# A change to a kernel

A Trainium2 kernel in Tile. Each change is traced through the code before it is run; then its result is given, and at the end why.

## The inputs

From the reference program:

~~~python
D_MODEL = 1024
BATCH = 1
SEQ = 256
DEPTH = 2
CHUNK = 64
Q_BLOCK = 128
HEAD_DIM = 64
N_HEADS_SB = 8
N_HEADS_DIFF = 4
N_HEADS_CHUNK = D_MODEL // HEAD_DIM
D_SB = N_HEADS_SB * HEAD_DIM
D_DIFF = N_HEADS_DIFF * 2 * HEAD_DIM
D_MIX = D_SB + D_DIFF
D_IN_EVEN = 3 * D_SB + 3 * D_DIFF
ROPE_THETA = 500000.0
ROT_DIM = HEAD_DIM // 4
LEFT_CHUNKS = 8
BAND = (LEFT_CHUNKS + 1) * CHUNK
REL_CLIP = 128
N_REL = 2 * REL_CLIP + 1
D_FF_DENSE = 2816
N_EXPERTS = 8
TOP_K = 2
D_FF_EXPERT = 3584
RMS_EPS = 1e-6
N_EVEN = (DEPTH + 1) // 2
N_ODD = DEPTH // 2
kernel_name = 'hybrid_stickbreak_diff_chunkband_moe_trunk'
F32 = jnp.float32
~~~

The reference program's inputs, by name, type and shape:

~~~text
x: float32 [1, 256, 1024]
positions: int32 [1, 256]
ev_attn_norm: float32 [1, 1024]
ev_w_in: float32 [1, 1024, 3072]
ev_q_norm: float32 [1, 64]
ev_k_norm: float32 [1, 64]
ev_lambda_q1: float32 [1, 64]
ev_lambda_k1: float32 [1, 64]
ev_lambda_q2: float32 [1, 64]
ev_lambda_k2: float32 [1, 64]
ev_subln: float32 [1, 128]
ev_w_out: float32 [1, 1024, 1024]
ev_ffn_norm: float32 [1, 1024]
ev_w_gate: float32 [1, 1024, 2816]
ev_w_up: float32 [1, 1024, 2816]
ev_w_down: float32 [1, 2816, 1024]
od_attn_norm: float32 [1, 1024]
od_w_qkv: float32 [1, 1024, 3072]
od_q_norm: float32 [1, 64]
od_k_norm: float32 [1, 64]
od_rel_bias: float32 [1, 16, 257]
od_w_out: float32 [1, 1024, 1024]
od_ffn_norm: float32 [1, 1024]
od_router: float32 [1, 1024, 8]
od_we_gate: float32 [1, 8, 1024, 3584]
od_we_up: float32 [1, 8, 1024, 3584]
od_we_down: float32 [1, 8, 3584, 1024]
~~~

## The kernel

This version passes the check below. Parts that the changes do not touch are left out, as marked.

~~~python
import math
from collections import deque
from contextlib import ExitStack, contextmanager
import concourse.bass as bass
import concourse.tile as tile
from concourse import mybir
from concourse._compat import with_exitstack
F32 = mybir.dt.float32
F32R = mybir.dt.float32r
BF = mybir.dt.bfloat16
I32 = mybir.dt.int32
U32 = mybir.dt.uint32
AF = mybir.ActivationFunctionType
OP = mybir.AluOpType
AX = mybir.AxisListType
EngineType = mybir.EngineType
P = 128
D = 1024
S = 256
T = S // P
KB = D // P
HD = 64
N_DF = 4
FFD = 2816
NE = 8
FFE = 3584
# ... lines 27 to 35 left out
MAIN, OV = 64, 32
GROUPS = P // OV
CAP = MAIN + OV
@with_exitstack
def kernel_body(ctx: ExitStack, tc: tile.TileContext, A: dict, out: bass.AP):
    nc = tc.nc
    consts = ctx.enter_context(tc.tile_pool(name="consts", bufs=1))
    raws = ctx.enter_context(tc.tile_pool(name="raws", bufs=RAW_A))
    wsp = ctx.enter_context(tc.tile_pool(name="wsp", bufs=SPLIT))
    sm = ctx.enter_context(tc.tile_pool(name="sm", bufs=2))
    wide = ctx.enter_context(tc.tile_pool(name="wide", bufs=1))
    psm = ctx.enter_context(tc.tile_pool(name="psm", bufs=2, space=bass.MemoryType.PSUM))
    def mm(o, lhsT, rhs, start, stop):
        nc.tensor.matmul(o, lhsT, rhs, start=start, stop=stop, skip_group_check=True)
    def act_set(name):
        return tc.keep_in_program_order(nc.scalar.preload_act_table_set(name)).ins
    def bank(tag):
        return psm.tile([P, 512], F32, name=tag)
# ... lines 54 to 67 left out
    def load_cols(segs, pieces=1):
# ... lines 69 to 80 left out
    def load_rows(w, r0, nr, pieces=1):
# ... lines 82 to 100 left out
    class Blocks:
        def __init__(self, raw):
            self.raw = raw
            self.parts = {}
        def ready(self, i, step=2):
# ... lines 106 to 121 left out
    class Feed:
        def __init__(self, loads):
            self.loads, self.raw, self.parts, self.at = iter(loads), [], [], 0
# ... lines 125 to 142 left out
    def in_order():
        bb = nc.cur_bb
        before = bb.bb.instructions[-1] if bb.bb.instructions else None
# ... lines 146 to 149 left out
        last = {}
        for i in traced[start:]:
            branch = "Conditional" in type(i).__name__
            for engine in COMPUTE if branch else (i.engine,):
                if engine not in COMPUTE:
                    continue
                if engine in last:
                    tc.add_manual_dep(i, last[engine], mybir.DependencyInfo(
# ... lines 158 to 171 left out
    first = [raw_tile() for _ in range(2)]
# ... lines 173 to 186 left out
    ident = consts.tile([P, P], F32, name="ident")
    nc.gpsimd.memset(ident, 1.0)
    nc.gpsimd.affine_select(ident, ident, pattern=[[1, P]], compare_op=OP.is_equal, fill=0.0,
                            base=0, channel_multiplier=-1)
    def rstd_of(ss, n, w, scale=1.0, name="ry"):
# ... lines 192 to 196 left out
        nc.scalar.activation(y, u, AF.Exp, scale=-0.5)
# ... lines 198 to 202 left out
    def split_from(hi, lo, src):
        nc.scalar.activation(hi, src, AF.Copy)
        nc.vector.tensor_tensor(lo, src, hi.bitcast(F32), op=OP.subtract)
    class Norm:
        def __init__(self, gcol):
            self.hT = [wide.tile([P, KB, S], F32R, name="hT" + s) for s in "hl"]
            self.ss = sm.tile([P, T, 2], F32, name="xss")
            self.gcol = gcol
        def turn(self, kbs):
            for k in kbs[::2]:
                pt = bank("tr").rearrange("p (b s) -> p b s", b=2)
                for b in range(2):
                    for t in range(T):
                        nc.tensor.transpose(pt[:, b, t * P:(t + 1) * P], x[:, t, (k + b) * P:(k + b + 1) * P], ident)
                g = [cst[:, self.gcol + k + b:self.gcol + k + b + 1] for b in range(2)]
                for b in range(2):
                    nc.scalar.activation(self.hT[0][:, k + b], pt[:, b], AF.Copy, scale=g[b])
                for b in range(2):
                    last = nc.vector.scalar_tensor_tensor(self.hT[1][:, k + b], pt[:, b], g[b],
                                                          self.hT[0][:, k + b].bitcast(F32), op0=OP.mult, op1=OP.subtract)
            return last.ins
        def squares(self, h, pool, tag, bufs=1):
# ... lines 225 to 227 left out
        def rstd(self):
            ss = sm.tile([P, T], F32, name="xs")
# ... lines 230 to 234 left out
    def trans_split(src, nkb, parts):
        for kb in range(0, nkb, 2):
            pt = bank("tr").rearrange("p (b s) -> p b s", b=2)
# ... lines 238 to 241 left out
    def trans_keep(src, dst, scale):
        for b in range(0, 4, 2):
            pt = bank("tr").rearrange("p (b s) -> p b s", b=2)
# ... lines 245 to 288 left out
    with ExitStack() as ph:
        act = ph.enter_context(tc.tile_pool(name="act0", bufs=1, reuse_waits="tile"))
# ... lines 291 to 308 left out
        def head_squares(o):
            ss = sm.tile([P, T, 8], F32, name="hss")
# ... lines 311 to 335 left out
        def diff_scores(hh):
            zs = [ztile() for _ in range(2)]
            for m in range(2):
                ps = slice(m * HD, m * HD + HD)
                mm(zs[m][:, 0:P], dqT[ps, hh, 0:P], dkT[ps, hh, 0:P], True, False)
            for m in range(2):
                ps = slice(m * HD, m * HD + HD)
# ... lines 343 to 347 left out
            sums = sm.tile([P, 2, T], F32, name="sums", bufs=4)
            e = act.tile([P, 2, 384], F32, name="e", bufs=2)
            for m in range(2):
# ... lines 351 to 354 left out
                for t, (a, w) in enumerate(SEG):
                    nc.scalar.activation(e[:, m, a:a + w], zs[m][:, a:a + w], AF.Exp, bias=mx[:, m, t:t + 1],
                                         scale=rm[:, t:t + 1], accum_out=sums[:, m, t:t + 1])
# ... lines 358 to 363 left out
            pt = bank("tr")
# ... lines 365 to 388 left out
        def stick_scores(h):
            hp, ps = h // 2, slice((h % 2) * HD, (h % 2) * HD + HD)
# ... lines 391 to 416 left out
        with in_order():
# ... lines 418 to 425 left out
            turned = []
# ... lines 427 to 442 left out
        part = act.tile([P, 2, P], F32, name="part")
# ... lines 444 to 446 left out
        both = act.tile([P, 2, P], F32R, name="both")
        nc.gpsimd.tensor_copy(both, part)
        suf, negones = both[:, 0], both[:, 1]
        identb = act.tile([P, P], BF, name="identb")
        nc.gpsimd.tensor_copy(identb, ident)
        late = act.tile([P, C_END - C_LAM], F32, name="late")
        nc.sync.dma_start(late, A["small"][:, C_LAM:])
        with tc.issue_after(turned[0]):
# ... lines 455 to 457 left out
            for t in range(T):
                nc.vector.tensor_scalar(ang[:, t, :], cst[:, C_FREQ:C_FREQ + 8], posf[:, t:t + 1], None, op0=OP.mult)
# ... lines 460 to 462 left out
            for nm, sh in (("cos", 0.25), ("sin", 0.0)):
# ... lines 464 to 466 left out
                nc.vector.tensor_scalar(kf, ang, 1.0 / (2.0 * math.pi), sh, op0=OP.mult, op1=OP.add)
                nc.vector.tensor_copy(ki, kf)
                nc.vector.tensor_copy(kf, ki)
                nc.vector.scalar_tensor_tensor(r, kf, -C1, ang, op0=OP.mult, op1=OP.add)
                nc.vector.scalar_tensor_tensor(r, kf, -C2, r, op0=OP.mult, op1=OP.add)
                if sh:
# ... lines 473 to 478 left out
        for m in range(2):
            for i, (nm, half) in enumerate((("cos", 0), ("sin", 1), ("cos", 1), ("sin", 0))):
                g = C_RG + m * ROT + half * 8
                nc.vector.tensor_tensor(rot[:, m, i], cs[nm], cst[:, None, g:g + 8].to_broadcast([P, T, 8]), op=OP.mult)
        dg = act.tile([P, 2], F32, name="dg")
        nc.vector.tensor_scalar(dg[:, 0:1], cst[:, C_DG:C_DG + 1], SCALE, None, op0=OP.mult)
# ... lines 485 to 490 left out
        o = products(norm, Blocks(load_cols([(w_in, 2048, 512)])), tag="zb")
        diff_prep(o, 1, rstd_of(head_squares(o), HD, T * 8))
        with tc.issue_after(logs), tc.issue_after(turned[0]):
# ... lines 494 to 519 left out
        acc = [[bank("mm") for _ in range(T)], [bank("za") for _ in range(T)]]
# ... lines 521 to 523 left out
        for h in range(2):
            rows_half(acc, h, four(oT, 1), wb, [(f, f) for f in range(4)], True, False)
        norm = last_rows(acc, four(oT, 0), Blocks(load_rows(w_out, 0, 4)), 4, lambda: Norm(C_GF0), (act, "sq"))
    with ExitStack() as ph:
        act = ph.enter_context(tc.tile_pool(name="act1", bufs=1, reuse_waits="tile"))
        wg, wu, wd = A["ev_w_gate"][0], A["ev_w_up"][0], A["ev_w_down"][0]
        acc = [[bank("za" if h else "zb") for t in range(T)] for h in range(2)]
        chunks = [(0, 256)] + [(c, 512) for c in range(256, FFD, 512)]
        def gate_up(c0, n, plan=None):
            a = act.tile([P, T, 512], F32, name="a", bufs=2)
            if n == 512:
                gb = Blocks(load_cols([(wg, c0, 512)]))
            else:
                gb = Blocks(load_cols([(wg, c0, n), (wu, c0, n)]))
# ... lines 538 to 542 left out
            for t in range(T):
                nc.scalar.activation(a[:, t, :n], g[t][:, :n], AF.Silu, scale=norm.rx[:, t:t + 1])
            us = [o[:, n:] for o in g]
            if n == 512:
                us = products(norm, Blocks(load_cols([(wu, c0, 512)])))
            for t in range(T):
                nc.vector.scalar_tensor_tensor(a[:, t, :n], us[t], norm.rx[:, t:t + 1], a[:, t, :n],
                                               op0=OP.mult, op1=OP.mult)
            aT = [act.tile([P, 4, S], F32R, name="aT" + s, bufs=2) for s in "hl"]
            trans_split(a, n // P, aT)
            return aT
        pend = None
        for c0, n in chunks:
            aT = gate_up(c0, n, None if c0 else head_start(norm))
            if pend:
                p0, pn, pT = pend
                wb = Blocks(load_rows(wd, p0, pn // P))
                for h in range(2):
                    rows_half(acc, h, pT, wb, [(f, f) for f in range(pn // P)], p0 == 0, False)
            pend = (c0, n, aT)
        act_set("natural_log_exp_and_others")
        norm = last_rows(acc, pend[2], Blocks(load_rows(wd, pend[0], 4)), 4, lambda: Norm(C_GA1), (act, "a", 2))
    w_qkv, w_out = A["od_w_qkv"][0], A["od_w_out"][0]
    oT = oT_tiles()
    with ExitStack() as ph:
        act = ph.enter_context(tc.tile_pool(name="act2", bufs=1, reuse_waits="tile"))
        hg = act.tile([P, 2], F32, name="hg")
        nc.vector.tensor_scalar(hg[:, 0:1], cst[:, C_HG:C_HG + 1], SCALE, None, op0=OP.mult)
        nc.vector.tensor_copy(hg[:, 1:2], cst[:, C_HG + 1:C_HG + 2])
        rel = A["rel"]
        wr = act.tile([P, KB, NE], F32, name="wr")
        nc.scalar.dma_start(wr, A["router"])
        split_from(wr16[:, :, 0:NE], wr16[:, :, NE:], wr)
        def band_scores(pr, qT, kT, rq):
            hp = pr % 4
            rb = act.tile([P, 2, S], F32, name="rb", bufs=2)
# ... lines 579 to 581 left out
            zs = [ztile() for _ in range(2)]
            for j in range(2):
                ps = slice(j * HD, j * HD + HD)
                mm(zs[j][:, 0:P], qT[ps, hp, 0:P], kT[ps, hp, 0:P], True, False)
            for j in range(2):
                ps = slice(j * HD, j * HD + HD)
                mm(zs[j][:, P:384], qT[ps, hp, P:S], kT[ps, hp, :], False, True)
            e = act.tile([P, 2, 384], F32, name="e", bufs=2)
            mx = sm.tile([P, 2, T], F32, name="mx", bufs=4)
            sums = sm.tile([P, 2, T], F32, name="sums", bufs=4)
            eTs = []
            for j in range(2):
                for t, (a, w) in enumerate(SEG):
                    nc.vector.scalar_tensor_tensor(e[:, j, a:a + w], zs[j][:, a:a + w], rq[:, t, 2 * hp + j:2 * hp + j + 1],
                                                   rb[:, j, w - 1::-1], op0=OP.mult, op1=OP.add)
                    nc.vector.tensor_reduce(mx[:, j, t:t + 1], e[:, j, a:a + w], axis=AX.X, op=OP.max, negate=True)
                for t, (a, w) in enumerate(SEG):
# ... lines 599 to 601 left out
                for t, (a, w) in enumerate(SEG):
                    nc.vector.tensor_scalar(e[:, j, a:a + w], e[:, j, a:a + w], sums[:, j, t:t + 1], None, op0=OP.mult)
                pt = bank("tr")
                for b in range(3):
                    nc.tensor.transpose(pt[:, b * P:(b + 1) * P], e[:, j, b * P:(b + 1) * P], ident)
                eT = act.tile([P, 384], F32, name="eT", bufs=8)
                nc.scalar.activation(eT, pt[:, :384], AF.Copy)
                eTs.append(eT)
            return eTs
        def band_out(pr, eTs, v):
            hp = pr % 4
            ov = bank("tr")
            cs = [slice((2 * hp + j) * HD, (2 * hp + j + 1) * HD) for j in range(2)]
# ... lines 615 to 618 left out
            split_from(oT[0][:, pr], oT[1][:, pr], ov[:, :S])
        QT, KT, RQ, V, E = {}, {}, {}, {}, {}
        def qk(half, plan=None):
# ... lines 622 to 635 left out
            nc.vector.tensor_tensor(k4, k4, r.rearrange("p (t h) -> p t h", t=T)[:, :, :, None]
                                    .to_broadcast([P, T, 8, HD]), op=OP.mult)
            def turn():
                trans_keep(n8[:, 1], KT[half], hg[:, 1:2])
            return turn
# ... lines 641 to 652 left out
        turn = qk(1)
        for pr in range(2, 4):
            band_out(pr, E[pr], V[0])
        turn()
        scores(range(4, 6))
        vv(1)
        scores(range(6, 8))
        acc = [[bank("mm") for _ in range(T)], [bank("za") for _ in range(T)]]
        for pr in range(4, 8):
            band_out(pr, E[pr], V[1])
    def rows_all(acc, aT, wb, nf, start):
        for f in range(nf):
            for h in range(2):
# ... lines 666 to 682 stand in the diff
        nk = max(1, 2048 // n)
        def load():
            r = piece()[:, 0:nk * n].rearrange("p (k c) -> p k c", c=n)
            nc.sync.dma_start(r, w[k * P:(k + nk) * P, c0:c0 + n].rearrange("(kb p) c -> p kb c", p=P))
            return r
        return load
    def rows_piece(w, r0):
        def load():
            r = piece().rearrange("p (j c) -> p j c", j=2)
# ... lines 692 to 706 stand in the diff
            for _ in range(skip):
                next(self.loads)
        def more(self, n):
            for _ in range(n):
                load = next(self.loads, None)
                if load:
                    self.tiles.append(load())
        def take(self, n):
            return [self.tiles.popleft() for _ in range(n)]
    with ExitStack() as ph:
        act = ph.enter_context(tc.tile_pool(name="act3", bufs=1, reuse_waits="tile"))
        rawb = ph.enter_context(tc.tile_pool(name="rawb", bufs=RAW_B, reuse_waits="tile"))
        iota8 = act.tile([P, 8], F32, name="iota8")
# ... lines 720 to 726 stand in the diff
                                channel_multiplier=-1)
        nc.gpsimd.memset(ones, 1.0)
        comb = act.tile([P, T, NE], F32, name="comb")
        sel = act.tile([P, T, NE], F32, name="sel")
        selx = act.tile([P, T, NE], F32, name="selx")
        pos = act.tile([P, T, NE], F32, name="pos")
        count = act.tile([P, NE], I32, name="count")
# ... lines 734 to 756 stand in the diff
                k = kbs[0]
                nc.vector.tensor_tensor(self.xg[:, k:k + 4], o[:, :, 0:CAP],
                                        cst[:, C_GF1 + k:C_GF1 + k + 4, None].to_broadcast([P, 4, CAP]), op=OP.mult)
        def rows_in(tiles):
            return [r[:, i] for r in tiles for i in range(r.shape[1])]
        def parts(n):
            h = n // 2
            return [(b, min(512, h - b)) for b in range(0, h, 512)]
        def groups(n):
            w = max(256, n // GROUPS // 256 * 256 + (256 if n // GROUPS % 256 else 0))
            return n // w, w
        def main_cols(o, rows, tiles, n, kb0):
            for b, (c, w) in zip(o, parts(n)):
                for kb, r in enumerate(rows_in(tiles), kb0):
                    for k in range(2):
                        at = k * n // 2 + c
                        mm(b[k * MAIN:(k + 1) * MAIN, 0:w], rows.xg[:, kb, 0:MAIN], r[:, at:at + w],
                           kb == 0, kb == KB - 1)
        def over_cols(o, rows, tiles, n, kb0):
            g, w = groups(n)
            for kb, r in enumerate(rows_in(tiles), kb0):
                for k in range(g):
                    mm(o[k * OV:(k + 1) * OV, 0:w], rows.xg[:, kb, MAIN:CAP], r[:, k * w:(k + 1) * w],
# ... lines 780 to 786 stand in the diff
                    nc.tensor.transpose(pt[:, i * P:i * P + np], a[0:np, c + j:c + 2 * P:2], ident[0:np, 0:np])
                nc.scalar.activation(dst[:, b:b + n].rearrange("p (i s) -> p i s", s=P)[:, :, 0:np],
                                     pt[:, 0:n].rearrange("p (i s) -> p i s", s=P)[:, :, 0:np], AF.Copy)
        def blocks(i0, tiles, w, m):
            found = []
            for i, r in enumerate(tiles, i0):
                for j in range(2):
                    found.append((2 * i + j, r[:, j], (i % (w // 256) * 2 + j) * P + i // (w // 256) * m))
            return found
        def main_down(y, aT, i0, tiles, n, start, stop):
            for f, r, at in blocks(i0, tiles, n // 2, MAIN):
                for k in range(2):
# ... lines 799 to 868 stand in the diff
                        s = slice(k * 512, k * 512 + 512)
                        nc.sync.dma_start(out[t * P:(t + 1) * P, s], total[0][:, t, s])
# ... lines 871 to 877 stand in the diff
                yield
                return
            with tc.If(rv > MAIN):
                with in_order():
                    yield
        total = []
        at = [0]
# ... lines 885 to 891 stand in the diff
            for o, (c, w) in zip(os, parts(n)):
                if us:
# ... lines 894 to 970 stand in the diff
                        nc.scalar.activation(a[:, 0:n // 2], g[0][:, 0:n // 2], AF.Copy)
# ... lines 972 to 1011 stand in the diff
        flow.enter_context(in_order())
        aT = four(oT, 1)
        def out_rows(h, f):
            for t in range(T):
                ts = slice(t * P, (t + 1) * P)
                mm3(acc[h][t], (aT[0][:, f, ts], aT[1][:, f, ts]), w2[f][h], False, f == 3)
        w2 = []
        for f in range(4):
            w2.append(feed.take(1))
            out_rows(0, f)
        residual(acc, 0)
# ... lines 1023 to 1029 stand in the diff
        norm.turn(LOW)
        feed.fill(6)
        out_rows(1, 2)
        out_rows(1, 3)
        norm.squares(0, act, "a")
        residual(acc, 1)
        feed.fill(7)
        pieces.more(2)
        pz = psm.tile([2 * NE, S], F32, name="zb")
        def logits(kbs):
            for j in range(2):
                for kb in kbs:
                    mm(pz, wr16[:, kb], norm.hT[j][:, kb], kb == 0 and j == 0, kb == KB - 1 and j == 1)
        g = [bank("mm") for _ in range(T)]
        wg = []
        def gate(t, p):
            if len(wg) <= p:
                wg.append(feed.take(0))
            for i in range(2):
                kb = 2 * p + i
                mm3(g[t], norm[t, kb], wg[p][i], kb == 0, kb == KB - 1)
        logits(LOW)
        gate(0, 0)
        norm.turn(HIGH)
        norm.squares(1, act, "a")
        gate(0, 1)
        gate(1, 0)
        logits(HIGH)
        zT = act.tile([P, 512], F32, name="a")[0:2 * NE, 0:S]
        nc.vector.tensor_copy(zT, pz)
        gate(1, 1)
        pl = bank("zb")[:, :T * NE].rearrange("p (t e) -> p t e", t=T)
        for t in range(T):
            for i in range(2):
                mm(pl[:, t], zT[:, t * P:(t + 1) * P], ident[0:2 * NE, i * NE:(i + 1) * NE], i == 0, i == 1)
        gate(0, 2)
# ... lines 1066 to 1074 left out
        for t in range(T):
            nc.vector.tensor_tensor(oh[:, t], iota8[:, None, :].to_broadcast([P, 2, 8]),
                                    if8[:, t, 0:2, None].to_broadcast([P, 2, 8]), op=OP.is_equal)
        selb = act.tile([P, T, NE], BF, name="selb")
        nc.vector.tensor_tensor(selb, oh[:, :, 0], oh[:, :, 1], op=OP.add)
        nc.vector.tensor_tensor(sel, oh[:, :, 0], oh[:, :, 1], op=OP.add)
        gt = act.tile([P, T, 4], F32, name="gt")
        nc.vector.tensor_tensor(gt[:, :, 0], m8[:, :, 1], m8[:, :, 0], op=OP.subtract)
        norm.rstd()
        for t in range(T):
            nc.vector.tensor_scalar(selx[:, t], sel[:, t], norm.rx[:, t:t + 1], None, op0=OP.mult)
        pp = bank("zb")[:, :(T + 1) * NE].rearrange("p (t e) -> p t e", t=T + 1)
        mm(pp[:, 0], tri, selb[:, 0], True, True)
        mm(pp[:, 1], tri, selb[:, 1], True, False)
        mm(pp[:, 1], ones, selb[:, 0], False, True)
        mm(pp[:, 2], ones, selb[:, 0], True, False)
        mm(pp[:, 2], ones, selb[:, 1], False, True)
        gate(1, 2)
        gate(0, 3)
# ... lines 1094 to 1099 stand in the diff
        nc.vector.tensor_reduce(mo, pp[:, T], axis=AX.X, op=OP.max)
        nc.vector.tensor_copy(most, mo)
        for t in range(T):
            nc.scalar.activation(gt[:, t, 1:2], gt[:, t, 0:1], AF.Exp, scale=norm.rx[:, t:t + 1])
        act_set("silu_and_others")
        sh = st[:, 0].rearrange("p (t c) -> p t c", t=T)
        nc.scalar.activation(sh[:, 0], g[0], AF.Silu, scale=norm.rx[:, 0:1])
        gate(1, 3)
        rows.gather(range(0, 4))
        nc.scalar.activation(sh[:, 1], g[1], AF.Silu, scale=norm.rx[:, 1:2])
        rows.gather(range(4, 8))
        nc.vector.tensor_scalar(gt[:, :, 2:3], gt[:, :, 1:2], 1.0, None, op0=OP.add)
        nc.vector.reciprocal(gt[:, :, 2:3], gt[:, :, 2:3])
        nc.vector.tensor_tensor(gt[:, :, 3:4], gt[:, :, 1:2], gt[:, :, 2:3], op=OP.mult)
        for t in range(T):
            nc.vector.tensor_scalar(comb[:, t], oh[:, t, 0], gt[:, t, 2:3], None, op0=OP.mult)
            nc.vector.scalar_tensor_tensor(comb[:, t], oh[:, t, 1], gt[:, t, 3:4], comb[:, t], op0=OP.mult, op1=OP.add)
# ... lines 1117 to 1135 stand in the diff
        experts(rows, pieces, first, rvs)
        flow.close()
        rv = nc.values_load(most[0:1, 0:1], min_val=0, max_val=S)
        for done in range(CAP, S, CAP):
            with tc.If(rv > done):
                nc.vector.tensor_scalar(pos, pos, -float(CAP), None, op0=OP.add)
                with in_order():
# ... lines 1143 to 1149 stand in the diff
        "od_we_gate", "od_we_up", "od_we_down")
def kernel(**inputs):
    import numpy as np
    import concourse.bacc as _bacc
    import concourse.tile as _tile
    from concourse.bass_utils import run_bass_kernel_spmd as _run
    nc = _bacc.Bacc("TRN2", target_bir_lowering=False, num_devices=1)
    one = {n: np.asarray(a)[0] for n, a in inputs.items()}
    arrays = {n: np.ascontiguousarray(inputs[n]) for n in _BIG}
    arrays["x"] = np.ascontiguousarray(one["x"])
    arrays["positions"] = np.ascontiguousarray(one["positions"].reshape(T, P).T)
    arrays["router"] = np.ascontiguousarray(one["od_router"].reshape(KB, P, NE).transpose(1, 0, 2))
# ... lines 1162 to 1165 left out
    arrays["small"] = np.ascontiguousarray(np.concatenate(
        [one[n].reshape(KB, P).T for n in ("ev_attn_norm", "ev_ffn_norm", "od_attn_norm", "od_ffn_norm")]
# ... lines 1168 to 1181 left out
~~~

## The check

Each version is built for the chip and then run in the instruction-level simulator with its race detector on. The run must end, and the outputs must be finite and agree with the reference within bounds. A version can fail by a data race, a semaphore race, a deadlock, NaN or inf, wrong values, a read of memory that it has not written, or a refusal by the build. The simulator fills memory that was never written with NaN and refuses most reads of bytes that still belong to an earlier tile. Tile gives a tile its slot at its first write; tiles of one tag take their slots in the order in which the code first writes them, while other ready work may be reordered; a deadlock over slots is found when the kernel is built.

## Change 1, to the kernel above

~~~diff
--- before.py
+++ after.py
@@ -666,17 +666,21 @@
                 rows_half(acc, h, aT, wb, [(f, f)], start and f == 0, False)
     rows_all(acc, four(oT, 0), Blocks(load_rows(w_out, 0, 4)), 4, True)
     eg, eu, ed = A["od_we_gate"][0], A["od_we_up"][0], A["od_we_down"][0]
-    def widths(e):
-        if e == 0:
-            return [512, 1024, 2048]
-        return [2048, 1024, 512] if e == NE - 1 else [1536, 2048]
-    def chunks_of(e):
-        c0, found = 0, []
-        for n in widths(e):
-            found.append((c0, n))
-            c0 += n
-        assert c0 == FFE
+    class Chunk:
+        def __init__(self, e, c0, n, i):
+            self.e, self.c0, self.n, self.i = e, c0, n, i
+            self.last = c0 + n == FFE
+    def order():
+        found = []
+        for e in range(0, NE, 2):
+            at, num = [0, 0], [0, 0]
+            for j, n in (((0, 512), (0, 1024), (1, 1536), (0, 2048), (1, 2048)) if e == 0 else ((0, 1536), (1, 2048), (0, 2048), (1, 1024), (1, 512)) if e == NE - 2 else ((0, 1536), (1, 1536), (0, 2048), (1, 2048))):
+                found.append(Chunk(e + j, at[j], n, num[j]))
+                at[j] += n
+                num[j] += 1
+            assert at == [FFE, FFE]
         return found
+    chunks = order()
     def piece():
         return raw_tile().rearrange("p a b -> p (a b)")
     def cols_piece(w, c0, n, k):
@@ -692,15 +696,17 @@
             nc.sync.dma_start(r, w[r0:r0 + 2 * P, :].rearrange("(p j) c -> p j c", j=2))
             return r
         return load
-    def pieces_of(e):
-        chunks = chunks_of(e)
-        for c, (c0, n) in enumerate(chunks):
-            for w in (eg[e], eu[e]):
-                for k in range(0, KB, max(1, 2048 // n)):
-                    yield cols_piece(w, c0, n, k)
-            for p0, pn in ([chunks[c - 1]] if c else []) + ([(c0, n)] if c == len(chunks) - 1 else []):
-                for r in range(p0, p0 + pn, 2 * P):
-                    yield rows_piece(ed[e], r)
+    def pieces_of():
+        def downs(q):
+            for r in range(q.c0, q.c0 + q.n, 2 * P):
+                yield rows_piece(ed[q.e], r)
+        for q, before in zip(chunks, [None] + chunks):
+            for w in (eg[q.e], eu[q.e]):
+                for k in range(0, KB, max(1, 2048 // q.n)):
+                    yield cols_piece(w, q.c0, q.n, k)
+            if before:
+                yield from downs(before)
+        yield from downs(chunks[-1])
     class Pieces:
         def __init__(self, loads, skip=0):
             self.loads, self.tiles = iter(loads), deque()
@@ -720,7 +726,7 @@
         nc.gpsimd.iota(iota8, pattern=[[1, 8]], base=0, channel_multiplier=0, allow_small_or_imprecise_dtypes=True)
         slots = act.tile([P, CAP], F32, name="slots")
         nc.gpsimd.iota(slots, pattern=[[1, CAP]], base=0, channel_multiplier=0, allow_small_or_imprecise_dtypes=True)
-        both = act.tile([P, 2, P], BF, name="both", tag="disp")
+        both = act.tile([P, 2, P], BF, name="both", tag="disp", bufs=2)
         tri, ones = both[:, 0], both[:, 1]
         nc.gpsimd.memset(tri, 1.0)
         nc.gpsimd.affine_select(tri, tri, pattern=[[1, P]], compare_op=OP.is_gt, fill=0.0, base=0,
@@ -734,23 +740,19 @@
         most = act.tile([P, 1], I32, name="most")
         aos = act.tile([P, 512], F32, name="aos")
         def dispatch(e):
-            dt = act.tile([P, T, 2 * P], F32, name="disp")
+            dt = act.tile([P, T, CAP], F32, name="disp", bufs=2)
             dx = act.tile([P, T, CAP], F32, name="dispx")
-            def hot(o, ss, t, value):
-                nc.vector.tensor_scalar(o, ss, pos[:, t, e:e + 1], value[:, t, e:e + 1], op0=OP.is_equal, op1=OP.mult)
-            for t in range(T):
-                hot(dx[:, t], slots, t, selx)
-            for t in range(T):
-                for b, (g, ss) in enumerate(((2, slots[:, 0:MAIN]), (GROUPS, slots[:, MAIN:CAP]))):
-                    hot(dt[:, t, b * P:(b + 1) * P].rearrange("p (g s) -> p g s", g=g),
-                        ss[:, None, :].to_broadcast([P, g, P // g]), t, sel)
+            for o, value in ((dx, selx), (dt, sel)):
+                for t in range(T):
+                    nc.vector.tensor_scalar(o[:, t], slots, pos[:, t, e:e + 1], value[:, t, e:e + 1], op0=OP.is_equal,
+                                            op1=OP.mult)
             return dt, dx
         class Rows:
             def __init__(self, e, room):
                 self.dt, self.dx = dispatch(e)
                 self.xg = room
             def gather(self, kbs):
-                o = bank("tr").rearrange("p (b s) -> p b s", b=4)
+                o = banks(1)[0].rearrange("p (b s) -> p b s", b=4)
                 for b, kb in enumerate(kbs):
                     for t in range(T):
                         mm(o[:, b, 0:CAP], x[:, t, kb * P:(kb + 1) * P], self.dx[:, t], t == 0, t == T - 1)
@@ -780,7 +782,7 @@
                        kb == 0, kb == KB - 1)
         def turn(a, np, w, dst, m):
             for b in range(0, w, 512):
-                pt = bank("tr")
+                pt = banks(1)[0]
                 n = min(512, w - b)
                 for i in range(n // P):
                     c, j = b + i // 2 * 256, i % 2
@@ -799,70 +801,76 @@
                     mm(y[k * MAIN:(k + 1) * MAIN], aT[:, at:at + MAIN], r[:, k * 512:(k + 1) * 512],
                        start and f == 0, stop and f == n // P - 1)
         def over_down(y, aT, i0, tiles, n, start, stop):
-            found = blocks(i0, tiles, groups(n)[1], OV)
-            for f0 in range(0, len(found), GROUPS):
-                for h in range(2):
-                    for f, r, at in found[f0:f0 + GROUPS]:
-                        k = f % GROUPS
-                        mm(y[h][k * OV:(k + 1) * OV], aT[:, at:at + OV], r[:, h * 512:(h + 1) * 512],
-                           start and f < GROUPS, stop and f >= n // P - GROUPS)
+            for f, r, at in blocks(i0, tiles, groups(n)[1], OV):
+                for k in range(GROUPS):
+                    mm(y[k * OV:(k + 1) * OV, 0:256], aT[:, at:at + OV], r[:, k * 256:(k + 1) * 256],
+                       start and f == 0, stop and f == n // P - 1)
         def sums():
             yx = act.tile([P, T, D], F32, name="yx")
             for t in range(T):
                 nc.scalar.activation(yx[:, t], x[:, t], AF.Copy)
             room = wide.tile([P, 2, 1024], F32R, name="oTl")
             return (yx, room[:, 0].rearrange("p (i c) -> p i c", i=2),
-                    room[:, 1, 0:2 * T * P].rearrange("p (g t s) -> p g t s", g=2, t=T))
-        class Scatter:
-            def __init__(self, e, rows):
-                self.e, self.rows = e, rows
+                    room[:, 1].rearrange("p (e g t s) -> p e g t s", e=2, g=2, t=T))
+        class Expert:
+            def __init__(self, e, rv):
+                self.e, self.rv = e, rv
+                self.y, self.yo = ys[e % 2], yos[e % 2]
+            def room(self):
+                self.rows = Rows(self.e, rooms[self.e % 2])
             def turn(self):
-                self.dT = total[2]
-                pt = bank("tr").rearrange("p (g t s) -> p g t s", g=2, t=T)
-                for g in range(2):
+                self.dT = total[2][:, self.e % 2]
+                pt = banks(1)[0].rearrange("p (g t s) -> p g t s", g=2, t=T)
+                for g, (n, ss) in enumerate(((MAIN, slice(0, MAIN)), (OV, slice(MAIN, CAP)))):
                     for t in range(T):
-                        nc.tensor.transpose(pt[:, g, t], self.rows.dt[:, t, g * P:(g + 1) * P], ident)
+                        for k in range(0, P, n):
+                            mm(pt[k:k + n, g, t], self.rows.dt[:, t, ss], ident, True, True)
                 nc.scalar.activation(self.dT, pt, AF.Copy)
             def add_to(self, t, h, o):
                 s = slice(h * 512, h * 512 + 512)
                 yx = total[0][:, t, s]
                 nc.vector.scalar_tensor_tensor(yx, o, comb[:, t, self.e:self.e + 1], yx, op0=OP.mult, op1=OP.add)
             def split(self):
-                split_from(total[1][:, 0], total[1][:, 1], y)
+                split_from(total[1][:, 0], total[1][:, 1], self.y)
+            def split_over(self, yy):
+                split_from(yy[:, 0], yy[:, 1], self.yo[:, 0:256])
             def main_sums(self, os, t, stop):
                 for i in range(2):
                     for k in range(2):
                         ps = slice(k * MAIN, (k + 1) * MAIN)
                         mm(os[k], self.dT[ps, 0, t], total[1][ps, i], i == 0, stop and i == 1)
-            def over_sums(self, o, yy, t, start):
-                for i in range(2):
-                    mm(o, self.dT[:, 1, t], yy[:, i], start and i == 0, i == 1)
+            def over_sums(self, os, yy, start):
+                for q in range(2):
+                    for t in range(T):
+                        for i in range(2):
+                            for h in range(2):
+                                k = 2 * h + q
+                                ps = slice(k * OV, (k + 1) * OV)
+                                mm(os[t][h][:, q * 256:(q + 1) * 256], self.dT[ps, 1, t], yy[ps, i], start and i == 0,
+                                   i == 1)
             def add(self, t):
-                os = [bank("tr") for _ in range(2)]
+                os = banks(2)
                 self.main_sums(os, t, True)
                 for k in range(2):
                     self.add_to(t, k, os[k])
             def add_over(self, yy):
-                for h in range(2):
-                    split_from(yy[:, 0], yy[:, 1], yo[h])
-                    for t in range(T):
-                        o = bank("tr")
-                        self.over_sums(o, yy, t, True)
-                        self.add_to(t, h, o)
-            def finish(self, over, rv):
-                yy = [split_room() for _ in range(2)]
+                self.split_over(yy)
+                os = [banks(2) for _ in range(T)]
+                self.over_sums(os, yy, True)
+                for t in range(T):
+                    for h in range(2):
+                        self.add_to(t, h, os[t][h])
+            def finish(self, over):
+                yy = split_room()
                 self.split()
-                with arm(rv):
+                with arm(self.rv):
                     over()
-                    for h in range(2):
-                        split_from(yy[h][:, 0], yy[h][:, 1], yo[h])
-                os = [[acc[0], acc[1]], [acc[2], bank("tr")]]
+                    self.split_over(yy)
+                os = [banks(2) for _ in range(T)]
                 for t in range(T):
-                    self.main_sums(os[t], t, rv is not None)
-                with arm(rv):
-                    for t in range(T):
-                        for h in range(2):
-                            self.over_sums(os[t][h], yy[h], t, False)
+                    self.main_sums(os[t], t, self.rv is not None)
+                with arm(self.rv):
+                    self.over_sums(os, yy, False)
                 for t in range(T):
                     for k in range(2):
                         self.add_to(t, k, os[t][k])
@@ -871,7 +879,7 @@
         def split_room():
             pool, tag = ring[0]
             ring.rotate(-1)
-            return pool.tile([P, 2, 2, 512], F32R, name=tag)[:, 0]
+            return pool.tile([P, 2, 2, 512], F32R, name=tag)[:, 0, :, 0:256]
         @contextmanager
         def arm(rv):
             if rv is None:
@@ -885,7 +893,7 @@
         def spans(n):
             return [(i, min(4, n - i)) for i in range(0, n, 4)]
         def banks(n, use=True):
-            found = [acc[(at[0] + i) % 3] for i in range(n)]
+            found = [spin[(at[0] + i) % len(spin)] for i in range(n)]
             at[0] += n * use
             return found
         def activate(a, os, n, us=None):
@@ -894,77 +902,84 @@
                     nc.vector.tensor_tensor(a[:, c:c + w], o[:, 0:w], a[:, c:c + w], op=OP.mult)
                 else:
                     nc.scalar.activation(a[:, c:c + w], o[:, 0:w], AF.Silu)
-        def expert(e, rows, feed, first, before, rvs):
-            s = Scatter(e, rows)
-            last = e == NE - 1
-            rv = rvs[e] if rvs else None
-            chunks = [n for _, n in chunks_of(e)]
-            nxt = None
-            def turn_main(c):
-                turn(held[-1], P, chunks[c] // 2, aTs[0][c % 2], MAIN)
-            def turn_over(c):
-                g, w = groups(chunks[c])
-                turn(ao, g * OV, w, aTs[1][c % 2], OV)
-            def down(c, final, turns=None):
-                n = chunks[c]
-                cuts = spans(n // 256)
+        def experts(rows, feed, first, rvs):
+            found = [Expert(e, rvs[e] if rvs else None) for e in range(NE)]
+            found[0].rows = rows
+            ao, turned, ready = aos, [], []
+            def turn_main(i):
+                turn(turned.pop(), P, chunks[i].n // 2, aTs[0][i % 2], MAIN)
+            def turn_over(i):
+                g, w = groups(chunks[i].n)
+                turn(ao, g * OV, w, aTs[1][i % 2], OV)
+            def down(i, turns=None):
+                q = chunks[i]
+                x, cuts = found[q.e], spans(q.n // 256)
                 for p, (i0, m) in enumerate(cuts):
-                    begin, end = not p, p == len(cuts) - 1
                     dn = feed.take(m)
-                    main_down(y, aTs[0][c % 2], i0, dn, n, c == 0, final)
-                    if turns is not None and begin:
+                    final = q.last and p == len(cuts) - 1
+                    main_down(x.y, aTs[0][i % 2], i0, dn, q.n, q.i == 0, q.last)
+                    def over():
+                        over_down(x.yo, aTs[1][i % 2], i0, dn, q.n, q.i == 0, q.last)
+                    if turns and not p:
                         turn_main(turns)
-                    def over():
-                        over_down(yo, aTs[1][c % 2], i0, dn, n, c == 0, final)
-                    if end and final:
-                        if last:
-                            s.finish(over, rv)
-                            return
-                        s.split()
-                        yy = act.tile([P, 2, 512], F32R, name="a")
-                    with arm(rv):
+                    if final and i == len(chunks) - 1:
+                        x.finish(over)
+                        return
+                    if final:
+                        x.split()
+                        yy = act.tile([P, 2, 512], F32R, name="a")[:, :, 0:256]
+                    same = turns and not p and chunks[turns].e == q.e
+                    with arm(x.rv):
                         over()
-                        if begin and turns is not None:
+                        if same:
                             turn_over(turns)
-                        if end and final:
-                            s.add_over(yy)
+                        if final:
+                            x.add_over(yy)
+                    if turns and not p and not same:
+                        with arm(found[chunks[turns].e].rv):
+                            turn_over(turns)
                     feed.more(m)
-            def cols(main, over, n, mid=None, begin=None, end=None):
+                if q.last:
+                    ready.append(x)
+            def cols(x, main, over, n, mid=None, end=None):
                 cuts = spans(KB // max(1, 2048 // n))
                 nk = max(1, 2048 // n)
                 for p, (i0, m) in enumerate(cuts):
                     tiles = feed.take(m)
-                    main_cols(main, rows, tiles, n, i0 * nk)
+                    main_cols(main, x.rows, tiles, n, i0 * nk)
                     if mid and not p:
-                        mid()
-                    if p == len(cuts) - 1 and end:
+                        mid[0]()
+                    if p == len(cuts) - 1:
                         end[0]()
-                    with arm(rv):
-                        over_cols(over, rows, tiles, n, i0 * nk)
-                        if not p and begin:
-                            begin()
-                        if p == len(cuts) - 1 and end:
+                    with arm(x.rv):
+                        over_cols(over, x.rows, tiles, n, i0 * nk)
+                        if p == len(cuts) - 1:
                             end[1]()
+                    if mid and not p:
+                        with arm(mid[1]):
+                            mid[2]()
                     feed.more(m)
-            ao, held = aos, []
-            for c, n in enumerate(chunks):
-                done = first and not c
+            for i, q in enumerate(chunks):
+                x, n = found[q.e], q.n
+                done = first and not i
+                before = ready.pop() if ready else None
                 m = len(parts(n))
                 og, ow = groups(n)
                 part = ao[0:og * OV, 0:ow]
                 def gate():
-                    held.append(act.tile([P, 1024], F32, name="a"))
-                    activate(held[-1], g, n)
+                    turned.insert(0, act.tile([P, 1024], F32, name="a"))
+                    activate(turned[0], g, n)
                 if done:
-                    held.append(act.tile([P, 1024], F32, name="a"))
+                    turned.append(act.tile([P, 1024], F32, name="a"))
                 else:
-                    g, go = banks(m), banks(1, False)[0]
-                    cols(g, go, n, (lambda: turn_main(0)) if c == 1 else None, (lambda: turn_over(0)) if c == 1 else None,
-                         (gate, lambda: nc.scalar.activation(part, go[0:og * OV, 0:ow], AF.Silu)))
-                if c == 0 and before:
+                    g = banks(m)
+                    go = banks(1)[0]
+                    mid = (lambda: turn_main(0), found[0].rv, lambda: turn_over(0)) if i == 1 else None
+                    cols(x, g, go, n, mid, (gate, lambda: nc.scalar.activation(part, go[0:og * OV, 0:ow], AF.Silu)))
+                if before:
                     before.add(0)
                 def up():
-                    a = held[-1]
+                    a = turned[0]
                     if done:
                         g = banks(1)
                         first(g[0], 0)
@@ -972,40 +987,35 @@
                     activate(a, u, n, True)
                 def up_over():
                     if done:
-                        go = bank("tr")
+                        go = banks(1)[0]
                         first(go, 1)
                         nc.scalar.activation(part, go[0:og * OV, 0:ow], AF.Copy)
                     nc.vector.tensor_tensor(part, uo[0:og * OV, 0:ow], part, op=OP.mult)
-                u, uo = banks(m), banks(1, False)[0]
-                cols(u, uo, n, None, None, (up, up_over))
-                if c == 0 and before:
+                u = banks(m)
+                uo = banks(1)[0]
+                cols(x, u, uo, n, None, (up, up_over))
+                if before:
                     before.add(1)
-                if c == len(chunks) - 1:
+                if q.last:
                     if not total:
                         total.extend(sums())
-                    s.turn()
-                    if not last:
-                        nxt = Rows(e + 1, rooms[(e + 1) % 2])
-                if c:
-                    down(c - 1, False, c)
-            if nxt:
-                nxt.gather(range(0, 4))
-                nxt.gather(range(4, 8))
-            down(len(chunks) - 1, True)
-            return nxt, s
-        def experts(rows, feed, first, rvs):
-            before = None
-            for e in range(NE):
-                rows, before = expert(e, rows, feed, first if e == 0 else None, before, rvs)
+                    x.turn()
+                to = chunks[i + 1] if i + 1 < len(chunks) else None
+                nxt = found[to.e] if to and to.i == 0 else None
+                if nxt:
+                    nxt.room()
+                if i:
+                    down(i - 1, i)
+                if nxt:
+                    nxt.rows.gather(range(0, 4))
+                    nxt.rows.gather(range(4, 8))
+            down(len(chunks) - 1)
         def loads():
             yield lambda: load_rows(w_out, 512, 4), 2
             end = [ring.pop() for _ in range(2)]
             ring.extend([(rawb, "rawb")] * RAW_B)
             ring.extend(end)
             yield lambda: load_cols([(eg[0], 0, 512)]), 2
-        def pieces():
-            for e in range(NE):
-                yield from pieces_of(e)
         feed = Feed(loads())
         rooms = []
         flow = ExitStack()
@@ -1023,7 +1033,7 @@
         norm = Norm(C_GF1)
         out_rows(1, 0)
         feed.fill(4)
-        pieces = Pieces(pieces(), 2)
+        pieces = Pieces(pieces_of(), 2)
         pieces.more(RAW_A + RAW_B - 2)
         feed.fill(5)
         out_rows(1, 1)
@@ -1094,6 +1104,7 @@
         nc.vector.tensor_copy(pos, pp[:, 0:T])
         st = wide.tile([P, 2, 1024], F32, name="oTh")
         rooms.append(st[:, 1, 0:KB * CAP].rearrange("p (k s) -> p k s", s=CAP))
+        spin = [bank("tr") for _ in range(2)]
         rows = Rows(0, rooms[0])
         nc.vector.tensor_copy(count, pp[:, T])
         mo = act.tile([P, 1], F32, name="mo")
@@ -1117,19 +1128,19 @@
         st2 = wide.tile([P, 2, 1024], F32, name="hTh")
         aTs = [[st2[:, i] for i in range(2)], [sh[:, i] for i in range(2)]]
         rooms.append(act.tile([P, KB, CAP], F32, name="xg"))
-        acc = [bank("mm"), bank("mm"), bank("za")]
-        y = bank("za")
-        yo = [bank("zb") for _ in range(2)]
+        spin.extend(bank("mm") for _ in range(2))
+        ys = [bank("za") for _ in range(2)]
+        yos = [bank("zb") for _ in range(2)]
         later = [(wsp, "w")] * SPLIT + [(wide, "hTl")] + [(act, "yx"), (wide, "oTl")]
         once.update(tag for _, tag in [(act, "yx"), (wide, "oTl")])
         ring.extendleft(reversed(later))
         pieces.more(len(later))
         def first(o, g):
-            w, n = (MAIN, 2) if not g else (OV, groups(512)[0])
+            w, n, ss = (OV, groups(512)[0], slice(MAIN, CAP)) if g else (MAIN, 2, slice(0, MAIN))
             h = 512 // n
             for t in range(T):
                 for k in range(n):
-                    mm(o[k * w:(k + 1) * w, 0:h], rows0.dt[:, t, g * P:g * P + w], sh[:, t, k * h:(k + 1) * h],
+                    mm(o[k * w:(k + 1) * w, 0:h], rows0.dt[:, t, ss], sh[:, t, k * h:(k + 1) * h],
                        t == 0, t == T - 1)
         rows0 = rows
         rvs = [nc.values_load(count[0:1, e:e + 1], min_val=0, max_val=S) for e in range(NE)]
@@ -1143,7 +1154,7 @@
                     rows = Rows(0, rooms[0])
                     rows.gather(range(0, 4))
                     rows.gather(range(4, 8))
-                    pieces = Pieces(p for e in range(NE) for p in pieces_of(e))
+                    pieces = Pieces(pieces_of())
                     pieces.more(len(ring))
                     experts(rows, pieces, None, None)
 _BIG = ("ev_w_in", "ev_w_out", "ev_w_gate", "ev_w_up", "ev_w_down", "od_w_qkv", "od_w_out",
~~~

### Trace

1. The hunks in order.
 - `widths`/`chunks_of` become `Chunk`, `order()` and one list `chunks` that interleaves the chunks of two experts.
 - `pieces_of` streams gate, up and the previous chunk's down rows over that list.
 - `both` and `disp` take `bufs=2`; `dt` shrinks from [P,T,256] to [P,T,CAP=96].
 - `gather`, `turn` and the sums take banks from `banks()` over `spin` (two "tr", then two "mm") instead of `bank("tr")` and `acc`.
 - `over_down` puts four 256-column quarters in one bank; `yo` goes from two banks per expert to one.
 - `Scatter` becomes `Expert`, with `ys`/`yos` indexed by e%2; `dT` gets an e axis in "oTl".
 - `Scatter.turn` uses plain matmuls against `ident`.
 - `expert` becomes one loop in `experts`; `first` reads `dt[:, t, ss]`.

2. Chunk sums. Pair 0: expert 0 gets 512+1024+2048=3584, expert 1 gets 1536+2048=3584. Last pair: expert 6 gets 1536+2048, expert 7 gets 2048+1024+512. Middle pairs: 1536+2048 each. The assert holds.

3. Does the piece order match the takes? For chunk i the stream gives gate(i), up(i), down(i-1), with down(last) at the end. The loop takes `cols` gate, `cols` up, then `down(i - 1, i)`, and `down(len(chunks) - 1)` last. For width 1536, nk=max(1,1)=1, so 8 pieces, and `spans(8)` gives (0,4),(4,4). For 512, nk=4, 2 pieces; `done` skips chunk 0's gate and up, four pieces in all. `Pieces(pieces_of(), 2)` skips two, while `feed` loads `load_cols([(eg[0], 0, 512)])` for the gate only. In the `done` branch only the gate `cols` is skipped; `cols(x, u, uo, ...)` still runs and takes 2 tiles. Two skipped matches. `down` takes n//256 tiles, matching `downs`. The count closes.

4. PSUM banks. "tr", "mm", "za", "zb" at bufs=2 give 8 banks. `spin = [bank("tr") ×2]` is created before `Rows(0)`. Any later `bank("tr")` would need a release. `gather`, `turn`, `Expert.turn` and `first(go,1)` now use `banks`. `rows.gather` runs before `spin.extend`, so it rotates over two tiles: at=0, then 1, leaving at[0]=2. After the extension the index is at%4. The two "mm" tiles replace `g`, last read by the Silu on `g[1]`, printed earlier. The "zb" tiles replace `pz`/`pl`/`pp`; `pp` is read by `pos`, `count` and `mo`, all earlier. The "za" tiles replace accumulators read by `residual`. These close by release order.

5. Do live banks collide within four-way rotation? Chunk 1 (1024): parts(1024) = h=512, m=1. g=1, go=1, u=1, uo=1, and turns take more. Chunk with n=2048: h=1024, m=2; g takes 2, go takes 1. Within `cols(gate)`, p=0 writes g0,g1 and then go under `arm`; p=1 continues; then `gate` and the activation drain them. `mid` applies only at i==1: m=1, g=1, go=1, then `turn_main(0)` takes one bank (256 columns, one step) and `turn_over(0)` one. That is four distinct banks while g and go are open. cuts for n=1024: nk=2, 4 pieces, one span; `end[0]` runs after `mid[0]`, and every bank is distinct. Chunk 1 passes.

6. Are other banks open across a rotation? In `down`, `turn_main(turns)` and `turn_over` use a bank at a time and drain it with the Copy; y/yo are outside spin. For u with m=2: g0,g1,go,u0, then u1 reuses g0, already drained by `gate`; Tile orders that. `before.add(0)` takes 2 after `cols` has drained. For `finish`: `os = [banks(2) for _ in range(T)]` takes all four, and no others are open. `add_over` likewise takes four; inside an `If` it drains all. `at` is Python state and advances for both branches equally. Rotation closes.

7. The `turned` list. i=0: append a0. i=1: `turn_main(0)` as `mid[0]` runs inside `cols`, before `gate` inserts; `turned.pop()` returns a0, leaving []. `gate` inserts a1 at 0; `up` uses turned[0]=a1; `down(0,1)` pops a1. At i=2 gate inserts a2, and `down(1,2)` pops a2. In the second `experts` (first=None), i=0 inserts a0, and i=1 is the same. The tag "a" takes the pool's `bufs=1` at these names, and `norm.squares(0, act, "a")` uses it with default 1; a0 is dead before a1's first write, since mid precedes `gate`. When `x.split()` then writes `yy` tag "a", `turn_main(turns)` has read its a. Closes.

8. `ao` is a single tile. `part` of chunk i is written in the gate's If; chunk i-1's `ao` was turned in `down(i-2,i-1)`, or in mid for chunk 0. At i=1 `over_cols` runs, then `end[1]` writes `part` from go for chunk 1, in the `arm` block, and only after that does `with arm(mid[1])` run `turn_over(0)`. So `end[1]` overwrites `aos` with chunk 1's Silu before chunk 0's over activations are turned? For n=1024, cuts=spans(8//2=4) = [(0,4)], one span, so p=0 is also the last. Old order: `begin()` came before `end[1]()` in the same block. New order: `end[1]()` then `mid[2]()`.

9. Does i==1 really hit 1024? `order()` begins (0,512),(0,1024). `groups(1024)`: 1024//4//256*256=256, so w=256 and g=4, part = ao[0:128,0:256]. `groups(512)`: 512//4//256*256=0, plus 256 as 128%256 is nonzero; w=max(256,256)=256, g=2; part = ao[0:64,0:256]. The rows and columns overlap, so chunk 0's product in `ao[0:64]` is replaced by silu(gate of chunk 1). `turn_over(0)` then turns that into `aTs[1][0]`, and `over_down` of chunk 0 uses it in `down(0, 1)`.

10. Is the overwrite reached? Both blocks run only when expert 0's count exceeds MAIN=64: `arm(x.rv)` and `arm(found[0].rv)` are the same register value. With 256 tokens and TOP_K=2 over 8 experts the mean is 64 per expert, so expert 0 has near even odds of overflow. In the later passes under `tc.If(rv > done)`, `rvs` is None, but that runs only above 96. If expert 0 has 64 or fewer rows, the stale overwrite does not reach the result. The counts themselves depend on drawn data not printed. In the overflow case the wrong rows are slots 64 to 95 of expert 0, missing the `up` factor on 512 of 3584 columns.

11. Other places. `over_down`: y[k*32:(k+1)*32, 0:256], four column groups, start at f==0 per quadrant; sound. `over_sums`: with start=True, q=0 and q=1 both start in one bank × quadrants; q=0's group completes (i=1) before q=1 starts for the same bank, and bit clearing leaves data, so it closes. With start=False after `main_sums`, the full 512 columns have bits set; it accumulates. Row tiles: k=2h+q at different partitions write different banks per h, but q=0 and q=1 write one bank from row tiles 0/32; the two writes to os[t][h] are separated by four or more matmuls to other banks, and the Trainium skill (PSUM page) flags row tiles only when simultaneous. `main_sums` has the same two row tiles, but into separate banks.

12. `Expert.turn`: `mm(pt[k:k+n,g,t], dt[:,t,ss], ident)` gives M=64 or 32, with start=True per sub-block; data finished earlier keeps its bytes. dT [P,2,2,128] is 512 words per e; "oTl" room[:,1] has 1024 words, which fits. `disp` bufs=2: `both` then dt0, dt1; the third dt takes `both`'s slot, already read. `room` for expert 1 comes before expert 0's `turn`, so two dt are live; expert 2's `room` follows both turns. It fits.

13. The first fault met is the order in `cols` at i==1: `end[1]` writes `aos` before `turn_over(0)` reads it. Tile orders the accesses as written, so no race or unwritten read results; the outcome is finite wrong values wherever expert 0 overflows 64 rows. The forecast is wrong values, uncertain only through expert 0's count.

Verdict before the run: it gives wrong values (chance of passing: 36 in 100).

### Result

The version failed with a data race.

~~~text
PsumBankConflict: PSUM bank conflict (core 0): PE WRITE(tr_3904) and the earlier PE WRITE(tr_3904) both use PSUM bank 3, partitions 0-31, and nothing orders them: the earlier instruction is PE instruction #2883 and engine PE is only synchronized with PE instructions through #2880. PSUM collision: two Tensor Engine matmuls from different row tiles (stationary operands at SBUF partitions 0 and 32, tiling mode 32x128) write the same PSUM bank quadrant (partitions 0-127 and 0-127) without ordering. The PE array runs different row tiles of one tiling mode concurrently; on trn2 this is NRT error 1004 (PSUM_COLLISION) at 4 or more fp32 columns per matmul and silently wrong sums at 1-2 columns.
Prior Instruction I-5504 :  PE Matmult wait:S[DVE_49]>=626 out=[dt.float32@tr_3904_set:[[512, 128], [1, 256]]] in=[dt.float32r@a_5466_set+512:[[1024, 32], [1, 256]], dt.float32r@oTl_4725_set+1792:[[2048, 32], [1, 128]]] start_tensor_calc=False stop_tensor_calc=True tile_size=(32, 128) tile_position=(0, 0) 
Current Instruction I-5510 :  PE Matmult out=[dt.float32@tr_3904_set+256:[[512, 128], [1, 256]]] in=[dt.float32r@a_5466_set+32768:[[1024, 32], [1, 256]], dt.float32r@oTl_4725_set+67328:[[2048, 32], [1, 128]]] start_tensor_calc=True stop_tensor_calc=False tile_size=(32, 128) tile_position=(32, 0) 
~~~

## Trying a fix

Both writes are PE matmuls into `tr_3904`, bank 3. I-5504 is `over_sums` with q=0, t=0, i=1, h=0, on row tile 0; I-5510, six later, is q=1, t=0, i=0, h=0, on row tile 32, offset +256. The change's `k = 2 * h + q` sends two row tiles into `os[t][h]`; step 11 cleared this by distance, which orders nothing. A repair must give each row tile its own bank: bank k can hold both t halves of 256 columns. `finish` accumulates through the same function onto 512-column main sums, so it must drain the over sums separately. Separately, step 9 holds: `end[1]` overwrites `aos` before `turn_over(0)` reads it, because `cols` lost the old `begin` order; the turn belongs between `over_cols` and `end[1]`.

~~~diff
--- before.py
+++ after.py
@@ -827,6 +827,6 @@
                             mm(pt[k:k + n, g, t], self.rows.dt[:, t, ss], ident, True, True)
                 nc.scalar.activation(self.dT, pt, AF.Copy)
-            def add_to(self, t, h, o):
-                s = slice(h * 512, h * 512 + 512)
+            def add_to(self, t, h, o, w=512):
+                s = slice(h * w, h * w + w)
                 yx = total[0][:, t, s]
                 nc.vector.scalar_tensor_tensor(yx, o, comb[:, t, self.e:self.e + 1], yx, op0=OP.mult, op1=OP.add)
@@ -840,13 +840,10 @@
                         ps = slice(k * MAIN, (k + 1) * MAIN)
                         mm(os[k], self.dT[ps, 0, t], total[1][ps, i], i == 0, stop and i == 1)
-            def over_sums(self, os, yy, start):
-                for q in range(2):
-                    for t in range(T):
-                        for i in range(2):
-                            for h in range(2):
-                                k = 2 * h + q
-                                ps = slice(k * OV, (k + 1) * OV)
-                                mm(os[t][h][:, q * 256:(q + 1) * 256], self.dT[ps, 1, t], yy[ps, i], start and i == 0,
-                                   i == 1)
+            def over_sums(self, os, yy):
+                for t in range(T):
+                    for i in range(2):
+                        for k in range(GROUPS):
+                            ps = slice(k * OV, (k + 1) * OV)
+                            mm(os[k][:, t * 256:(t + 1) * 256], self.dT[ps, 1, t], yy[ps, i], i == 0, i == 1)
             def add(self, t):
                 os = banks(2)
@@ -856,9 +853,9 @@
             def add_over(self, yy):
                 self.split_over(yy)
-                os = [banks(2) for _ in range(T)]
-                self.over_sums(os, yy, True)
+                os = banks(GROUPS)
+                self.over_sums(os, yy)
                 for t in range(T):
-                    for h in range(2):
-                        self.add_to(t, h, os[t][h])
+                    for k in range(GROUPS):
+                        self.add_to(t, k, os[k][:, t * 256:(t + 1) * 256], 256)
             def finish(self, over):
                 yy = split_room()
@@ -866,10 +863,8 @@
                 with arm(self.rv):
                     over()
-                    self.split_over(yy)
+                    self.add_over(yy)
                 os = [banks(2) for _ in range(T)]
                 for t in range(T):
-                    self.main_sums(os[t], t, self.rv is not None)
-                with arm(self.rv):
-                    self.over_sums(os, yy, False)
+                    self.main_sums(os[t], t, True)
                 for t in range(T):
                     for k in range(2):
@@ -954,9 +949,8 @@
                     with arm(x.rv):
                         over_cols(over, x.rows, tiles, n, i0 * nk)
+                        if mid and not p:
+                            mid[1]()
                         if p == len(cuts) - 1:
                             end[1]()
-                    if mid and not p:
-                        with arm(mid[1]):
-                            mid[2]()
                     feed.more(m)
             for i, q in enumerate(chunks):
@@ -975,5 +969,5 @@
                     g = banks(m)
                     go = banks(1)[0]
-                    mid = (lambda: turn_main(0), found[0].rv, lambda: turn_over(0)) if i == 1 else None
+                    mid = (lambda: turn_main(0), lambda: turn_over(0)) if i == 1 else None
                     cols(x, g, go, n, mid, (gate, lambda: nc.scalar.activation(part, go[0:og * OV, 0:ow], AF.Silu)))
                 if before:
~~~

Each spin bank now receives over sums from one row tile only, and reuse waits for the vector reads. Bank count stays four; a start on the t=1 half clears bits but keeps the finished t=0 data. In `finish` the over sums drain before the main sums reuse the banks, and the scaled adds total the same. Chunk 1 belongs to expert 0, so its arm also fits `turn_over(0)`. The remaining risk is a further fault behind this early stop, in the last expert or the later passes. Chance of passing: 80 in 100.

The patched version passed the check.

The passing run confirms that the collision is gone; it did not run on a chip. The patch cures the fault and gives up accumulating over sums onto main sums in `finish`. No run tested the `aos` reorder alone. "A repair must give each row tile its own bank" and "must drain" are too strong: a wait between the q groups would also do. "Each spin bank" holds per `over_sums` call, since `banks` rotates. "The scaled adds total the same" holds up to rounding, since the over sums are now scaled and added apart from the main sums.

## Why change 1 failed

The deciding rule is in the message and on the Trainium skill's PSUM page: different row tiles of one tiling mode may not write one bank quadrant unordered. Column halves do not separate them. Before the change, `self.dT[:, 1, t]` used all 128 rows, so these sums came from one row tile.

Chip harm is unclear: the skill reports error 1004 for overlapping row tiles, but also matmuls starting and completing in program order, and later matmuls on row tile 0 stand between this pair (not run).

The trace in hindsight. Step 11 met the hazard and dismissed it: "the two writes to os[t][h] are separated by four or more matmuls to other banks". It assumed that distance orders row tiles, and no wait lies between them. Having noted a rule that applies when the writes are simultaneous, the step named no line that prevents it.

Steps 8 and 9 read the code order correctly, and the patched version restores the turn before `end[1]()`. The failing run stopped at the collision, and the passing run already had the reorder. Step 10's "near even odds" has no printed support, and step 13 ranked that conditional fault first and forecast wrong values; its "no race" covers only the `aos` accesses, not the writes of step 11. Step 10 also describes the overwrite wrongly as "missing the `up` factor": by step 9, `ao[0:64]` would hold the Silu of chunk 1's gate, in place of chunk 0's product.

Smaller slips did not decide the result. Step 3 first says that `done` skips chunk 0's gate and up, which it then corrects to the gate alone. Step 7 has `x.split()` writing `yy`, which `split_over` writes. Step 11 calls the row tiles of `main_sums` the same two, though its 64-row slices start at 0 and 64. In step 12 the second `dt`, not the third, takes the slot of `both`.

To carry over. When a matmul is split into 32-row or 64-row operand slices, list for each PSUM bank quadrant every row tile of one tiling mode that writes it; intervening matmuls and disjoint columns do not satisfy the checker, so either keep one row tile of that mode per bank quadrant or find the wait or explicit drain between the writes.
